# A change to a kernel

A Trainium2 kernel in Tile. Each change is traced through the code before it is run; then its result is given, and at the end why.

## The reference

~~~python
import jax, jax.numpy as jnp
from jax import lax
import numpy as np
D_MODEL = 1024
BATCH = 1
SEQ = 256
DEPTH = 2
D_POOL = D_MODEL // 2
POOL_WINDOWS = (2, 4, 8, 16)
N_POOL_GROUPS = len(POOL_WINDOWS)
POOL_GROUP = D_POOL // N_POOL_GROUPS
D_ATTN = D_MODEL // 2
HEAD_DIM = 64
N_HEADS = D_ATTN // HEAD_DIM
DILATED_PATTERNS = ((128, 1), (512, 4), (2048, 16))
Q_BLOCK = 128
D_IN = D_POOL + 3 * D_ATTN
D_FF = 2816
N_EXPERTS = 8
TOP_K = 2
D_FF_EXPERT = 3584
EPS = 1e-6
N_DENSE = (DEPTH + 1) // 2
N_MOE = DEPTH // 2
kernel_name = "hybrid_pool_dilated_attn_moe_block"
def rmsnorm(x, g):
    xf = x.astype(jnp.float32)
    y = xf * lax.rsqrt(jnp.mean(xf * xf, axis=-1, keepdims=True) + EPS)
    return (y * g.astype(jnp.float32)).astype(x.dtype)
def pool_mixer(u, w_pool, pool_scale):
    B, S, _ = u.shape
    uf = u.astype(jnp.float32)
    c = jnp.concatenate([jnp.zeros((B, 1, D_POOL), jnp.float32), jnp.cumsum(uf, axis=1)], axis=1)
    t = jnp.arange(S)
    diffs = []
    for gi, w in enumerate(POOL_WINDOWS):
        sl = slice(gi * POOL_GROUP, (gi + 1) * POOL_GROUP)
        cg = c[..., sl]
        lo = jnp.maximum(t + 1 - w, 0)
        win_sum = cg[:, 1:] - cg[:, lo]
        cnt = (t + 1 - lo).astype(jnp.float32)[None, :, None]
        diffs.append(win_sum / cnt - uf[..., sl])
    d = jnp.stack(diffs, axis=2).astype(u.dtype)
    z = jnp.einsum('bsgc,gce->bsge', d, w_pool).reshape(B, S, D_POOL)
    return rmsnorm(z, pool_scale)
def dilated_attention(q, k, v):
    B, H, S, Dh = q.shape
    nb = S // Q_BLOCK
    scale = HEAD_DIM ** -0.5
    qb = q.reshape(B, H, nb, Q_BLOCK, Dh).transpose(2, 0, 1, 3, 4)
    def block(args):
        bi, qblk = args
        pos = bi * Q_BLOCK + jnp.arange(Q_BLOCK)
        outs, lses = [], []
        for window, dil in DILATED_PATTERNS:
            n_keys = window // dil + 1
            kidx = pos[:, None] - dil * jnp.arange(n_keys)[None, :]
            valid = kidx >= 0
            kidx = jnp.maximum(kidx, 0)
            kg = k[:, :, kidx]
            vg = v[:, :, kidx]
            s = jnp.einsum('bhqd,bhqjd->bhqj', qblk, kg).astype(jnp.float32) * scale
            s = jnp.where(valid[None, None], s, -jnp.inf)
            m = jnp.max(s, axis=-1, keepdims=True)
            p = jnp.exp(s - m)
            den = jnp.sum(p, axis=-1, keepdims=True)
            o = jnp.einsum('bhqj,bhqjd->bhqd', p, vg.astype(jnp.float32)) / den
            outs.append(o)
            lses.append(m + jnp.log(den))
        wts = jax.nn.softmax(jnp.concatenate(lses, axis=-1), axis=-1)
        o = jnp.einsum('bhqp,pbhqd->bhqd', wts, jnp.stack(outs, axis=0))
        return o.astype(q.dtype)
    ob = lax.map(block, (jnp.arange(nb), qb))
    return ob.transpose(1, 2, 0, 3, 4).reshape(B, H, S, Dh)
def hybrid_mixer(h, w_in, w_pool, pool_scale, attn_gain, w_out):
    B, S, _ = h.shape
    proj = h @ w_in
    u = proj[..., :D_POOL]
    q, k, v = jnp.split(proj[..., D_POOL:], 3, axis=-1)
    to_heads = lambda t: t.reshape(B, S, N_HEADS, HEAD_DIM).transpose(0, 2, 1, 3)
    y_a = pool_mixer(u, w_pool, pool_scale)
    o = dilated_attention(to_heads(q), to_heads(k), to_heads(v))
    y_b = rmsnorm(o.transpose(0, 2, 1, 3).reshape(B, S, D_ATTN), attn_gain)
    return jnp.concatenate([y_a, y_b], axis=-1) @ w_out
def swiglu(h, wg, wu, wd):
    return (jax.nn.silu(h @ wg) * (h @ wu)) @ wd
def moe_swiglu(h, w_router, wg, wu, wd):
    B, S, D = h.shape
    xt = h.reshape(-1, D)
    logits = (xt @ w_router).astype(jnp.float32)
    top_v, top_i = lax.top_k(logits, TOP_K)
    gates = jax.nn.softmax(top_v, axis=-1)
    gate = jnp.sum(jax.nn.one_hot(top_i, N_EXPERTS, dtype=jnp.float32) * gates[..., None], axis=1)
    y = jnp.zeros_like(xt)
    for e in range(N_EXPERTS):
        y = y + gate[:, e:e + 1].astype(xt.dtype) * swiglu(xt, wg[e], wu[e], wd[e])
    return y.reshape(B, S, D)
def setup_inputs(seed: int = 0) -> dict:
    key = jax.random.key(seed)
    ks = jax.random.split(key, 20)
    f32 = jnp.float32
    nrm = lambda k, shape, fan_in: jax.random.normal(k, shape, f32) * (fan_in ** -0.5)
    gain = lambda k, shape: 1.0 + 0.05 * jax.random.normal(k, shape, f32)
    return {
        "x": jax.random.normal(ks[0], (BATCH, SEQ, D_MODEL), f32),
        "norm_mix": gain(ks[1], (DEPTH, D_MODEL)),
        "w_in": nrm(ks[2], (DEPTH, D_MODEL, D_IN), D_MODEL),
        "w_pool": nrm(ks[3], (DEPTH, N_POOL_GROUPS, POOL_GROUP, POOL_GROUP), POOL_GROUP),
        "pool_scale": gain(ks[4], (DEPTH, D_POOL)),
        "attn_gain": gain(ks[5], (DEPTH, D_ATTN)),
        "w_out": nrm(ks[6], (DEPTH, D_MODEL, D_MODEL), D_MODEL),
        "norm_ffn": gain(ks[7], (DEPTH, D_MODEL)),
        "ffn_wg": nrm(ks[8], (N_DENSE, D_MODEL, D_FF), D_MODEL),
        "ffn_wu": nrm(ks[9], (N_DENSE, D_MODEL, D_FF), D_MODEL),
        "ffn_wd": nrm(ks[10], (N_DENSE, D_FF, D_MODEL), D_FF),
        "w_router": nrm(ks[11], (N_MOE, D_MODEL, N_EXPERTS), D_MODEL),
        "moe_wg": nrm(ks[12], (N_MOE, N_EXPERTS, D_MODEL, D_FF_EXPERT), D_MODEL),
        "moe_wu": nrm(ks[13], (N_MOE, N_EXPERTS, D_MODEL, D_FF_EXPERT), D_MODEL),
        "moe_wd": nrm(ks[14], (N_MOE, N_EXPERTS, D_FF_EXPERT, D_MODEL), D_FF_EXPERT),
        "final_norm": gain(ks[15], (D_MODEL,)),
    }
def reference(x, norm_mix, w_in, w_pool, pool_scale, attn_gain, w_out, norm_ffn,
              ffn_wg, ffn_wu, ffn_wd, w_router, moe_wg, moe_wu, moe_wd, final_norm):
    for l in range(DEPTH):
        h = rmsnorm(x, norm_mix[l])
        x = x + hybrid_mixer(h, w_in[l], w_pool[l], pool_scale[l], attn_gain[l], w_out[l])
        h = rmsnorm(x, norm_ffn[l])
        if l % 2 == 0:
            i = l // 2
            x = x + swiglu(h, ffn_wg[i], ffn_wu[i], ffn_wd[i])
        else:
            i = l // 2
            x = x + moe_swiglu(h, w_router[i], moe_wg[i], moe_wu[i], moe_wd[i])
    return rmsnorm(x, final_norm)
_drawn_inputs = setup_inputs
def setup_inputs(seed=0):
    import zlib
    import numpy as np
    out = dict(_drawn_inputs(seed))
    spreads = {}
    factors = {}
    for name, (base, spread) in spreads.items():
        noise = np.random.default_rng([zlib.crc32(name.encode()), seed]).standard_normal(out[name].shape)
        drawn = base * np.exp(spread * noise) if base else spread * noise
        out[name] = __import__('jax').numpy.asarray(drawn.astype(out[name].dtype))
    for name, factor in factors.items():
        out[name] = (out[name] * factor).astype(out[name].dtype)
    return out
~~~

## The kernel

This version passes the check below. Parts that the changes do not touch are left out, as marked.

~~~python
from contextlib import ExitStack
import numpy as np
import concourse.bass as bass
import concourse.tile as tile
from concourse import mybir
from concourse.bass import ds
from concourse._compat import with_exitstack
F32 = mybir.dt.float32
F32R = mybir.dt.float32r
BF16 = mybir.dt.bfloat16
I32 = mybir.dt.int32
AF = mybir.ActivationFunctionType
ALU = mybir.AluOpType
AX = mybir.AxisListType
P = 128
SEQ = 256
NT = 2
D = 1024
NK = 8
DEPTH = 2
NH = 8
HD = 64
NG = 4
D_FF = 2816
NFU = D_FF // 256
NE = 8
D_FFE = 3584
NC_E = D_FFE // 512
EPS = 1e-6
NEG = -1e30
PIECE = 2048
VROW = NH * 65 + 64
PAD = 16
HALF = PIECE // 2
RAW_BUFS = 9
MORE_BUFS = 5
SPLIT_BUFS = 4
XG_BUFS = 8
G_MIX = 0
G_FFN = 16
G_POOL = 32
G_ATTN = 40
G_END = 48
C_ID = 0
C_GAIN = 128
C_CT = C_GAIN + G_END
C_BIAS = C_CT + 384
C_INV = C_BIAS + 384
C_TRI = C_INV + 64
C_TIE = C_TRI + 128
C_FIN = C_CT
C_IOTA = C_FIN + D
C_END = C_IOTA + 128
@with_exitstack
def hybrid_kernel(ctx: ExitStack, tc: tile.TileContext, x_d, cst_d, fin_d, router_d,
                  wpool_d, win_d, wout_d, ffn_d, moe_d, out_d):
    nc = tc.nc
    const = ctx.enter_context(tc.tile_pool(name="const", bufs=1))
    ring = ctx.enter_context(tc.tile_pool(name="ring", bufs=RAW_BUFS))
    small = ctx.enter_context(tc.tile_pool(name="small", bufs=2))
    work = ctx.enter_context(tc.tile_pool(name="work", bufs=2))
    ps = ctx.enter_context(tc.tile_pool(name="ps", bufs=2, space=bass.MemoryType.PSUM))
    xs = const.tile([P, NT, D], F32, name="xs")
    cst = const.tile([P, C_END], F32, name="cst")
    router = const.tile([P, NK, NE], F32, name="router")
# ... lines 66 to 69 left out
    ident = cst[:, C_ID:C_ID + P]
    junk = const.tile([P, 512], BF16, name="junk")
    half = const.tile([P, 1], F32, name="half")
# ... lines 73 to 76 left out
    def nm(s):
        uid[0] += 1
        return f"{s}_{uid[0]}"
    def bank(tag, bufs):
        return ps.tile([P, 512], F32, tag=tag, name=nm("ps" + tag), bufs=bufs)
    def bank_a():
        return bank("A", 4)
    def bank_s():
        return bank("S", 2)
    def bank_t():
        return bank("T", 2)
    more = []
    turn = [0]
    def raw_tile():
        i = turn[0]
        turn[0] += 1
        if more and i % (RAW_BUFS + MORE_BUFS) >= RAW_BUFS:
            return more[0].tile([P, PIECE], F32, tag="more", name=nm("raw"), bufs=MORE_BUFS)
        return ring.tile([P, PIECE], F32, tag="raw", name=nm("raw"), bufs=RAW_BUFS)
    class Split:
        def __init__(self, src, eng=None):
            raw = raw_tile()
            nc.sync.dma_start(raw, src)
            self.parts = []
            for i in range(2):
                hi = ring.tile([P, HALF], F32R, tag="hi", name=nm("hi"), bufs=SPLIT_BUFS)
                lo = ring.tile([P, HALF], F32R, tag="lo", name=nm("lo"), bufs=SPLIT_BUFS)
                part = raw[:, i * HALF:(i + 1) * HALF]
                nc.scalar.activation(hi, part, AF.Copy)
                (eng or nc.vector).tensor_tensor(lo, part, hi.bitcast(F32), op=ALU.subtract)
                self.parts.append((hi, lo))
        def at(self, c0, n):
            i, c = divmod(c0, HALF)
            return tuple(v[:, c:c + n] for v in self.parts[i])
    stage = Split
    def mm3(out, x, w, first, last, x_moves=False):
        for i, (a, b) in enumerate(((x[0], w[0]), (x[1], w[0]), (x[0], w[1]))):
            lhs, rhs = (b, a) if x_moves else (a, b)
            nc.tensor.matmul(out, lhs, rhs, start=first and i == 0, stop=last and i == 2)
    def sumsq(ss, i, src, n):
        nc.scalar.activation(junk, src, AF.Square, scale=n ** -0.5, accum_out=ss[:, i:i + 1])
    def rstd_to(out, ss, parts):
        mean = small.tile([P, 1], F32, tag="mean", name=nm("mean"), bufs=4)
        if parts == 2:
            nc.vector.tensor_scalar(mean, ss[:, 0:1], ss[:, 1:2], EPS, op0=ALU.add, op1=ALU.add)
        else:
            nc.vector.tensor_scalar(mean, ss[:, 0:1], EPS, None, op0=ALU.add)
        nc.gpsimd.tensor_tensor(out, mean, half, op=ALU.pow)
    def new_ss():
        return small.tile([P, 2], F32, tag="ss", name=nm("ss"), bufs=4)
    def split_evac(hi, lo, src, g):
        if g is None:
            nc.scalar.activation(hi, src, AF.Copy)
            nc.vector.tensor_tensor(lo, src, hi.bitcast(F32), op=ALU.subtract)
        else:
            nc.scalar.activation(hi, src, AF.Copy, scale=g)
            nc.vector.scalar_tensor_tensor(lo, src, g, hi.bitcast(F32), op0=ALU.mult, op1=ALU.subtract)
    def gain(base, k):
        return gains[:, base + k:base + k + 1]
    def turned(src, nk, hi, lo, k0, t, gbase):
        for kb in range(0, nk, 4):
            pt = bank_t()
            for k in range(4):
                nc.tensor.transpose(pt[:, k * P:(k + 1) * P], src[:, (kb + k) * P:(kb + k + 1) * P], ident)
            for k in range(4):
                split_evac(hi[:, k0 + kb + k, t * P:(t + 1) * P], lo[:, k0 + kb + k, t * P:(t + 1) * P],
                           pt[:, k * P:(k + 1) * P], gain(gbase, kb + k))
    class Norm:
        def __init__(self):
            self.r = small.tile([P, NT], F32, tag="r", name=nm("r"), bufs=2)
        def of(self, t):
            return self.r[:, t:t + 1]
        def add(self, t, acc, prev):
            for nb in range(2):
                v = xs[:, t, nb * 512:(nb + 1) * 512]
                if prev is None:
                    nc.vector.tensor_tensor(v, v, acc[nb, t], op=ALU.add)
                else:
                    nc.vector.scalar_tensor_tensor(v, acc[nb, t], prev.of(t), v, op0=ALU.mult, op1=ALU.add)
        def stats(self, t):
            ss = new_ss()
            for nb in range(2):
                sumsq(ss, nb, xs[:, t, nb * 512:(nb + 1) * 512], D)
            rstd_to(self.of(t), ss, 2)
        def spread(self, pool):
            bank = bank_t()
            one = pool.tile([P, P], F32, tag="one", name=nm("one"), bufs=1)
            nc.gpsimd.memset(one, 1.0)
            for t in range(NT):
                diag = pool.tile([P, P], F32, tag="diag", name=nm("diag"), bufs=2)
                nc.vector.tensor_scalar(diag, ident, self.of(t), None, op0=ALU.mult)
                nc.tensor.matmul(bank[:, t * P:(t + 1) * P], one, diag, start=True, stop=True)
            bc = pool.tile([P, SEQ], F32, tag="rbc", name=nm("rbc"), bufs=1)
            nc.vector.tensor_copy(bc, bank[:, 0:SEQ])
            return bc.unsqueeze(1).to_broadcast([P, 2, SEQ])
    def tok(hi, lo, k, t):
        return hi[:, k, t * P:(t + 1) * P], lo[:, k, t * P:(t + 1) * P]
    def hpair(pool):
        return (pool.tile([P, NK, SEQ], F32R, tag="hh", name=nm("hh"), bufs=2),
                pool.tile([P, NK, SEQ], F32R, tag="hl", name=nm("hl"), bufs=2))
    def mixer(l, pool, norm, hh, hl):
        wpool = pool.tile([P, NG, P], F32, tag="wpool", name=nm("wpool"), bufs=1)
        va = pool.tile([P, NT, VROW], F32, tag="va", name=nm("va"), bufs=1)
        nc.gpsimd.memset(va, 1.0)
        up = pool.tile([P, NG, PAD + SEQ], F32, tag="up", name=nm("up"), bufs=1)
        nc.gpsimd.memset(up[:, :, 0:PAD], 0.0)
        qT = pool.tile([P, 4, SEQ], F32, tag="qT", name=nm("qT"), bufs=1)
        kT = pool.tile([P, 4, SEQ], F32, tag="kT", name=nm("kT"), bufs=1)
        def proj_t(piece, evac):
            w = stage(win_d[l, piece])
            pb = bank_a()
            for cb in range(2):
                for k in range(NK):
                    mm3(pb[:, cb * 256:(cb + 1) * 256], (hh[:, k, :], hl[:, k, :]), w.at(k * 256 + cb * P, P),
                        k == 0, k == NK - 1, x_moves=True)
            evac(pb.rearrange("p (c t) -> p c t", c=2))
        def scores(h):
# ... lines 194 to 200 left out
            m = small.tile([P, 2], F32, tag="m", name=nm("m"), bufs=4)
            nc.vector.tensor_reduce(m[:, 0:1], sb[:, 0:128], axis=AX.X, op=ALU.max)
            nc.vector.tensor_reduce(m[:, 1:2], sb[:, 128:384], axis=AX.X, op=ALU.max)
            nm_ = small.tile([P, 2], F32, tag="nm", name=nm("nm"), bufs=4)
            nc.vector.tensor_tensor(nm_, m, negr, op=ALU.mult)
            p = pool.tile([P, 512], F32, tag="p", name=nm("p"), bufs=4)
# ... lines 207 to 222 left out
        identb = pool.tile([P, P], BF16, tag="identb", name=nm("identb"), bufs=1)
        nc.vector.tensor_copy(identb, ident)
        biasb = pool.tile([P, 384], BF16, tag="biasb", name=nm("biasb"), bufs=1)
        nc.vector.tensor_copy(biasb, cst[:, C_BIAS:C_BIAS + 384])
        negr = small.tile([P, NT], F32, tag="negr", name=nm("negr"), bufs=2)
# ... lines 228 to 235 left out
        y = [pool.tile([P, D], F32, tag="xn", name=nm("y"), bufs=2) for t in range(NT)]
        for h in range(NH):
# ... lines 238 to 241 left out
            pm = pool.tile([P, 384], F32, tag="pm", name=nm("pm"), bufs=2)
# ... lines 243 to 247 left out
            rd = small.tile([P, 2], F32, tag="rd", name=nm("rd"), bufs=4)
# ... lines 249 to 253 left out
        yh, yl = hpair(pool)
        dT = up[:, :, PAD:]
        def y_part(k0, t, src, gbase):
            part = y[t][:, k0 * P:k0 * P + 512]
            ss = new_ss()
            sumsq(ss, 0, src, 512)
            r = small.tile([P, 1], F32, tag="ry", name=nm("ry"), bufs=4)
            rstd_to(r, ss, 1)
            nc.vector.tensor_scalar(part, src, r, None, op0=ALU.mult)
            turned(part, 4, yh, yl, k0, t, gbase)
        for g2 in range(2):
# ... lines 265 to 267 left out
            for step in range(2 * g2 + 2):
# ... lines 269 to 271 left out
                nxt = pool.tile([P, 2, PAD + SEQ], F32, tag=f"win{step % 2}", name=nm("win"), bufs=1)
# ... lines 273 to 279 left out
                head = pool.tile([P, PAD], F32, tag="head", name=nm("head"), bufs=2)
# ... lines 281 to 288 left out
        def out_proj(kh, nb, t, w):
            for k in range(4):
                kk = 4 * kh + k
                mm3(acc[nb, t], tok(yh, yl, kk, t), w.at(k * 512, 512), kk == 4, kk == 3)
# ... lines 293 to 298 left out
        for nb in range(2):
# ... lines 300 to 304 left out
    def dense_ffn(l, i, pool, norm, hh, hl):
        acc = {(nb, t): bank_a() for t in range(NT) for nb in range(2)}
        def gated(a, ub):
            nc.vector.tensor_tensor(a, a, ub, op=ALU.mult)
            return a
        def a_tile(n):
            return work.tile([P, 512], F32, tag="a", name=nm("a"), bufs=2)[:, 0:n]
        def parted(a):
            ah = pool.tile([P, 512], F32R, tag="p", name=nm("ah"), bufs=4)
            al = pool.tile([P, 512], F32R, tag="p", name=nm("al"), bufs=4)
            split_evac(ah, al, a, None)
            return ah, al
# ... lines 317 to 332 left out
        def up_unit(j):
# ... lines 334 to 346 left out
            return parted(gated(a, banks[1]))
        def down_part(j, parts, w, t):
            for kk in range(2):
                c = kk * 256 + t * P
                for nb in range(2):
                    mm3(acc[nb, t], (parts[0][:, c:c + P], parts[1][:, c:c + P]), w.at(kk * D + nb * 512, 512),
                        j == 0 and kk == 0, j == NFU - 1 and kk == 1)
        prev = first_unit()
# ... lines 355 to 363 left out
        last = [(NFU - 2 + n, (prev, parts)[n], stage(ffn_d[i, NFU - 2 + n, 2])) for n in range(2)]
        return acc, lambda t: [down_part(j, p, w, t) for j, p, w in last]
    def handover(pool, gbase, acc=None, close=None, prev=None):
        norm = Norm()
        hh, hl = hpair(pool)
        for t in range(NT):
            if close is not None:
                close(t)
                norm.add(t, acc, prev)
            turned(xs[:, t, :], NK, hh, hl, 0, t, gbase)
            norm.stats(t)
        return norm, hh, hl
    def moe(l, pool, acc, close):
        hnh = pool.tile([P, NT, D], F32R, tag="hnh", name="hnh", bufs=1)
        hnl = pool.tile([P, NT, D], F32R, tag="hnl", name="hnl", bufs=1)
        logits = pool.tile([P, NT, NE], F32, tag="logits", name="logits", bufs=1)
        sel = pool.tile([P, NT, NE], BF16, tag="sel", name="sel", bufs=1)
        tie = cst[:, C_TIE:C_TIE + 64].rearrange("p (e j) -> p e j", j=NE)
        norm = Norm()
        grouter = pool.tile([P, NK, NE], F32, tag="grouter", name="grouter", bufs=1)
        nc.vector.tensor_tensor(grouter, router, gains[:, G_FFN + l * NK:G_FFN + (l + 1) * NK].unsqueeze(2)
                                .to_broadcast([P, NK, NE]), op=ALU.mult)
        trib = pool.tile([P, P], BF16, tag="trib", name="trib", bufs=1)
        nc.gpsimd.tensor_copy(trib, cst[:, C_TRI:C_TRI + P])
        oneb = pool.tile([P, P], BF16, tag="oneb", name="oneb", bufs=1)
        nc.gpsimd.memset(oneb, 1.0)
        def route(t):
            xn = xs[:, t, :]
            lb = bank_s()
            for kb in range(0, NK, 4):
# ... lines 394 to 396 left out
                hk = work.tile([P, 512], F32, tag="a", name=nm("hk"), bufs=2)
# ... lines 398 to 405 left out
            lt = pool.tile([NE, P], F32, tag="lt", name=nm("lt"), bufs=2)
# ... lines 407 to 413 left out
            gt = pool.tile(shape, F32, tag="gt", name=nm("gt"), bufs=2)
            eq = pool.tile(shape, F32, tag="eq", name=nm("eq"), bufs=2)
# ... lines 416 to 419 left out
            rank = pool.tile([P, NE], F32, tag="rank", name=nm("rank"), bufs=2)
# ... lines 421 to 423 left out
        for t in range(NT):
            close(t)
            norm.add(t, acc, None)
            route(t)
        cb = bank_s()
        nc.tensor.matmul(cb[:, 0:8], trib, sel[:, 0, :], start=True, stop=True)
        nc.tensor.matmul(cb[:, 8:16], oneb, sel[:, 0, :], start=True, stop=False)
        nc.tensor.matmul(cb[:, 8:16], trib, sel[:, 1, :], start=False, stop=True)
        slot = pool.tile([P, NT, NE], F32, tag="slot", name="slot", bufs=1)
        nc.vector.tensor_tensor(slot, sel, cb[:, 0:16].rearrange("p (t e) -> p t e", e=NE), op=ALU.mult)
        def dispatch(pm, ns):
            xg = []
            for k in range(NK):
                gb = bank_t()
                n = 0
                for part in (hnh, hnl):
                    for t in range(NT):
                        nc.tensor.matmul(gb[:, 0:ns * P], part[:, t, k * P:(k + 1) * P], pm[:, t, 0:ns * P],
                                         start=n == 0, stop=n == 3)
                        n += 1
                xh = pool.tile([P, 2 * P], F32R, tag="xh", name=nm("xh"), bufs=XG_BUFS)
                xl = pool.tile([P, 2 * P], F32R, tag="xl", name=nm("xl"), bufs=XG_BUFS)
                split_evac(xh[:, 0:ns * P], xl[:, 0:ns * P], gb[:, 0:ns * P], gain(G_FFN + l * NK, k))
                xg.append((xh, xl))
            rb = bank_t()
            for col in range(ns):
                for t in range(NT):
                    nc.tensor.matmul(rb[:, col:col + 1], pm[:, t, col * P:(col + 1) * P].bitcast(F32), norm.of(t),
                                     start=t == 0, stop=t == NT - 1)
            rslot = pool.tile([P, 2], F32, tag="rslot", name=nm("rslot"), bufs=2)
            nc.vector.tensor_copy(rslot[:, 0:ns], rb[:, 0:ns])
            return xg, rslot
        def slot_mask(pm, t, col, slot_col):
            nc.vector.tensor_scalar(pm[:, t, col * P:(col + 1) * P], cst[:, C_IOTA:C_IOTA + P],
                                    slot_col, None, op0=ALU.is_equal)
        def combine(y, pm, col, gate_col, last=False):
            tb = bank_t()
            for t in range(NT):
                nc.tensor.transpose(tb[:, t * P:(t + 1) * P], pm[:, t, col * P:(col + 1) * P].bitcast(F32), ident)
            pT = pool.tile([P, NT * P], F32R, tag="pT", name=nm("pT"), bufs=1)
            nc.vector.tensor_copy(pT, tb[:, 0:NT * P])
            for nb in range(2):
                if last and nb:
                    yh, yl = [work.tile([P, 512], F32R, tag="a", name=nm("y"), bufs=2) for i in range(2)]
                else:
                    yh = pool.tile([P, 512], F32R, tag="ah", name=nm("yh"), bufs=1)
                    yl = pool.tile([P, 512], F32R, tag="al", name=nm("yl"), bufs=1)
                split_evac(yh, yl, y[nb], None)
                for t in range(NT):
                    sb = bank_t()
                    nc.tensor.matmul(sb, pT[:, t * P:(t + 1) * P], yh, start=True, stop=False)
                    nc.tensor.matmul(sb, pT[:, t * P:(t + 1) * P], yl, start=False, stop=True)
                    xv = xs[:, t, nb * 512:(nb + 1) * 512]
                    nc.vector.scalar_tensor_tensor(xv, sb, gate_col(t), xv, op0=ALU.mult, op1=ALU.add)
                    if last and nb:
                        final_stats(t)
        def up_chunk(src, xg, col, eng=None):
            pb = bank_a()
            for i in range(2):
                w = stage(src(i), eng)
                for k in range(4):
                    x = tuple(v[:, col * P:(col + 1) * P] for v in xg[4 * i + k])
                    mm3(pb, x, w.at(k * 512, 512), i == 0 and k == 0, i == 1 and k == 3)
            return pb
        def act_chunk(gb, ub, r):
            a = work.tile([P, 512], F32, tag="a", name=nm("a"), bufs=2)
            nc.scalar.activation(a, gb, AF.Silu, scale=r)
            nc.vector.tensor_tensor(a, a, ub, op=ALU.mult)
            return a
        def turn_chunk(a):
            tb = bank_t()
            for j in range(4):
                nc.tensor.transpose(tb[:, j * P:(j + 1) * P], a[:, j * P:(j + 1) * P], ident)
            ah = pool.tile([P, 512], F32R, tag="ah", name=nm("ah"), bufs=1)
            al = pool.tile([P, 512], F32R, tag="al", name=nm("al"), bufs=1)
            split_evac(ah, al, tb, None)
            return ah, al
        def down_chunk(src, y, ah, al, first, last):
            for i in range(2):
                w = stage(src(4 + i))
                for kk in range(2):
                    j = 2 * i + kk
                    for nb in range(2):
                        mm3(y[nb], (ah[:, j * P:(j + 1) * P], al[:, j * P:(j + 1) * P]),
                            w.at(kk * D + nb * 512, 512), first and j == 0, last and j == 3)
        prev = None
        def flush():
            nonlocal prev
            if prev is None:
                return
            a, src, c, y, done = prev
            ah, al = turn_chunk(a)
            down_chunk(src, y, ah, al, c == 0, c == NC_E - 1)
            if done is not None:
                done()
            prev = None
        def expert(e_src, xg, rslot, col, done):
            nonlocal prev
            y = None
            for c in range(NC_E):
                src = lambda i, c=c: e_src(c, i)
                gb = up_chunk(src, xg, col, nc.gpsimd if prev is None else None)
                turned = None
                if prev is not None:
                    turned = turn_chunk(prev[0])
                ub = up_chunk(lambda i, s=src: s(2 + i), xg, col)
                a = act_chunk(gb, ub, rslot[:, col:col + 1])
                if prev is not None:
                    _, psrc, pc, py, pdone = prev
                    down_chunk(psrc, py, *turned, pc == 0, pc == NC_E - 1)
                    if pdone is not None:
                        pdone()
                if c == 0:
                    y = [bank_s() for nb in range(2)]
                prev = (a, src, c, y, (lambda y=y: done(y)) if c == NC_E - 1 else None)
        def open_pair(ep):
            pm = pool.tile([P, NT, 2 * P], F32R, tag="pm", name=nm("pm"), bufs=2)
            for t in range(NT):
                for col in range(2):
                    slot_mask(pm, t, col, slot[:, t, 2 * ep + col:2 * ep + col + 1])
            return pm, *dispatch(pm, 2)
        pair = open_pair(0)
        nb_ = bank_t()
        for t in range(NT):
            nc.tensor.matmul(nb_[:, 0:NE], oneb, sel[:, t, :], start=t == 0, stop=t == NT - 1)
        most = pool.tile([P, 1], F32, tag="most", name="most", bufs=1)
        nc.vector.tensor_reduce(most, nb_[:, 0:NE], axis=AX.X, op=ALU.max)
        most_i = pool.tile([P, 1], I32, tag="most_i", name="most_i", bufs=1)
        nc.vector.tensor_copy(most_i, most)
        counts = pool.tile([P, NE], F32, tag="counts", name="counts", bufs=1)
        nc.vector.tensor_copy(counts, nb_[:, 0:NE])
        gate = pool.tile([P, NT, NE], F32, tag="gate", name="gate", bufs=1)
        mx = pool.tile([P, NT], F32, tag="mx", name="mx", bufs=1)
        nc.vector.tensor_reduce(mx, logits, axis=AX.X, op=ALU.max)
        dif = pool.tile([P, NT, NE], F32, tag="dif", name="dif", bufs=1)
# ... lines 559 to 561 left out
        den = pool.tile([P, NT], F32, tag="den", name="den", bufs=1)
        nc.vector.tensor_reduce(den, dif, axis=AX.X, op=ALU.add)
        rden = pool.tile([P, NT], F32, tag="rden", name="rden", bufs=1)
        nc.vector.reciprocal(rden, den)
        nc.vector.tensor_tensor(rden, rden, norm.r, op=ALU.mult)
        nc.vector.tensor_tensor(gate, dif, rden.unsqueeze(2).to_broadcast([P, NT, NE]), op=ALU.mult)
        nc.gpsimd.dma_start(fin, fin_d.partition_broadcast(P))
        for ep in range(NE // 2):
            pm, xg, rslot = pair if ep == 0 else open_pair(ep)
            for col in range(2):
                e = 2 * ep + col
                expert(lambda c, i, e=e: moe_d[e, c, i], xg, rslot, col,
                       lambda y, pm=pm, col=col, e=e: combine(y, pm, col, lambda t: gate[:, t, e:e + 1],
                                                                  last=e == NE - 1))
        flush()
        n_most = nc.values_load(most_i[0:1, 0:1], min_val=0, max_val=SEQ,
                                skip_runtime_bounds_check_because="a count of the 256 tokens")
        with tc.If(n_most > P):
            with tc.For_i(0, NE) as e:
                cnt = small.tile([P, 1], I32, tag="cnt", name="cnt")
# ... lines 582 to 584 left out
                with tc.If(n_e > P):
                    sg_ = small.tile([P, 2, NT], F32, tag="slot_gate", name="slot_gate")
                    for t in range(NT):
                        nc.vector.tensor_scalar(sg_[:, 0, t:t + 1], slot[:, t, ds(e, 1)], float(P), None, op0=ALU.subtract)
                        nc.vector.tensor_copy(sg_[:, 1, t:t + 1], gate[:, t, ds(e, 1)])
                    pm = pool.tile([P, NT, 2 * P], F32R, tag="pm", name="pm_over", bufs=2)
                    for t in range(NT):
                        slot_mask(pm, t, 0, sg_[:, 0, t:t + 1])
                    xg, rslot = dispatch(pm, 1)
                    expert(lambda c, i: moe_d[ds(e, 1), c, i].rearrange("a p d -> p (a d)"), xg, rslot, 0,
                           lambda y: combine(y, pm, 0, lambda t: sg_[:, 1, t:t + 1]))
                    flush()
            for t in range(NT):
                final_stats(t)
    fin = cst[:, C_FIN:C_FIN + D]
    rfin = const.tile([P, NT], F32, name="rfin")
    def final_stats(t):
        ss = new_ss()
        for nb in range(2):
            sumsq(ss, nb, xs[:, t, nb * 512:(nb + 1) * 512], D)
        rstd_to(rfin[:, t:t + 1], ss, 2)
    with tc.tile_pool(name="dense", bufs=2) as pool:
# ... lines 607 to 612 left out
    with tc.tile_pool(name="moe", bufs=2, reuse_waits="tile") as pool, \
            tc.tile_pool(name="more", bufs=MORE_BUFS, reuse_waits="tile") as extra:
        more.append(extra)
        moe(1, pool, acc, close)
    with tc.tile_pool(name="fin", bufs=4) as pool:
        for t in range(NT):
            for nb in range(2):
                cols = slice(nb * 512, (nb + 1) * 512)
                o = pool.tile([P, 512], F32, tag="o", name=nm("o"))
# ... lines 622 to 624 left out
def _constants():
    c = np.zeros((P, C_END), np.float32)
    i = np.arange(P)
    c[:, C_ID:C_ID + P] = np.eye(P)
    def mult(q, k):
        d = q - k
        n = (d <= 128).astype(np.int64) + (d % 4 == 0) + (d % 16 == 0)
        return np.where(d >= 0, n, 0)
# ... lines 633 to 643 left out
def _by_k(w, k0, nk, c0, ncol):
    return w[k0 * P:(k0 + nk) * P, c0:c0 + ncol].reshape(nk, P, ncol).transpose(1, 0, 2).reshape(P, nk * ncol)
def _layout(a):
    f = {n: np.asarray(v) for n, v in a.items()}
    cols = lambda v: v.reshape(-1, P).T
# ... lines 649 to 672 left out
    cst = _constants()
# ... lines 674 to 686 left out
def kernel(**inputs):
# ... lines 688 to 691 left out
    for name, v in _layout(inputs).items():
        v = np.ascontiguousarray(v)
        arrays[f"in_{name}"] = v
        args.append(nc.dram_tensor(f"in_{name}", v.shape, mybir.dt.from_np(v.dtype), kind="ExternalInput").ap())
    args.append(nc.dram_tensor("out", (SEQ, D), F32, kind="ExternalOutput").ap())
# ... lines 697 to 701 left out
~~~

## The check

Each version is built for the chip and then run in the instruction-level simulator with its race detector on. The run must end, and the outputs must be finite and agree with the reference within bounds. A version can fail by a data race, a semaphore race, a deadlock, NaN or inf, wrong values, a read of memory that it has not written, or a refusal by the build. The simulator fills memory that was never written with NaN and refuses most reads of bytes that still belong to an earlier tile. Tile gives a tile its slot at its first write; tiles of one tag take their slots in the order in which the code first writes them, while other ready work may be reordered; a deadlock over slots is found when the kernel is built.

## Change 1, to the kernel above

~~~diff
--- before.py
+++ after.py
@@ -11,6 +11,7 @@
 I32 = mybir.dt.int32
 AF = mybir.ActivationFunctionType
 ALU = mybir.AluOpType
+EngineType = mybir.EngineType
 AX = mybir.AxisListType
 P = 128
 SEQ = 256
@@ -36,6 +37,7 @@
 MORE_BUFS = 5
 SPLIT_BUFS = 4
 XG_BUFS = 8
+LOOKAHEAD = 3
 G_MIX = 0
 G_FFN = 16
 G_POOL = 32
@@ -94,17 +96,20 @@
             return more[0].tile([P, PIECE], F32, tag="more", name=nm("raw"), bufs=MORE_BUFS)
         return ring.tile([P, PIECE], F32, tag="raw", name=nm("raw"), bufs=RAW_BUFS)
     class Split:
-        def __init__(self, src, eng=None):
-            raw = raw_tile()
-            nc.sync.dma_start(raw, src)
-            self.parts = []
-            for i in range(2):
-                hi = ring.tile([P, HALF], F32R, tag="hi", name=nm("hi"), bufs=SPLIT_BUFS)
-                lo = ring.tile([P, HALF], F32R, tag="lo", name=nm("lo"), bufs=SPLIT_BUFS)
-                part = raw[:, i * HALF:(i + 1) * HALF]
-                nc.scalar.activation(hi, part, AF.Copy)
-                (eng or nc.vector).tensor_tensor(lo, part, hi.bitcast(F32), op=ALU.subtract)
-                self.parts.append((hi, lo))
+        def __init__(self, src, whole=True):
+            self.raw = raw_tile()
+            nc.sync.dma_start(self.raw, src)
+            self.parts = [None, None]
+            if whole:
+                for i in range(2):
+                    self.part(i)
+        def part(self, i):
+            hi = ring.tile([P, HALF], F32R, tag="hi", name=nm("hi"), bufs=SPLIT_BUFS)
+            lo = ring.tile([P, HALF], F32R, tag="lo", name=nm("lo"), bufs=SPLIT_BUFS)
+            v = self.raw[:, i * HALF:(i + 1) * HALF]
+            nc.scalar.activation(hi, v, AF.Copy)
+            nc.vector.tensor_tensor(lo, v, hi.bitcast(F32), op=ALU.subtract)
+            self.parts[i] = (hi, lo)
         def at(self, c0, n):
             i, c = divmod(c0, HALF)
             return tuple(v[:, c:c + n] for v in self.parts[i])
@@ -431,118 +436,195 @@
         nc.tensor.matmul(cb[:, 8:16], trib, sel[:, 1, :], start=False, stop=True)
         slot = pool.tile([P, NT, NE], F32, tag="slot", name="slot", bufs=1)
         nc.vector.tensor_tensor(slot, sel, cb[:, 0:16].rearrange("p (t e) -> p t e", e=NE), op=ALU.mult)
-        def dispatch(pm, ns):
-            xg = []
-            for k in range(NK):
-                gb = bank_t()
-                n = 0
-                for part in (hnh, hnl):
+        def slot_mask(pm, t, col, slot_col):
+            return nc.vector.tensor_scalar(pm[:, t, col * P:(col + 1) * P], cst[:, C_IOTA:C_IOTA + P],
+                                           slot_col, None, op0=ALU.is_equal)
+        class Dispatch:
+            def __init__(self, pm, ns):
+                self.pm, self.n = pm, ns * P
+                self.xg = []
+                self.banks = {}
+                self.rslot = pool.tile([P, 2], F32, tag="rslot", name=nm("rslot"), bufs=2)
+            def gather(self, j):
+                bank = self.banks[j] = bank_a()
+                for i in range(2):
+                    k = 2 * j + i
+                    n = 0
+                    for part in (hnh, hnl):
+                        for t in range(NT):
+                            nc.tensor.matmul(bank[:, i * 256:i * 256 + self.n], part[:, t, k * P:(k + 1) * P],
+                                             self.pm[:, t, 0:self.n], start=n == 0, stop=n == 3)
+                            n += 1
+            def evac(self, j):
+                bank = self.banks.pop(j)
+                for i in range(2):
+                    xh = pool.tile([P, 2 * P], F32R, tag="xh", name=nm("xh"), bufs=XG_BUFS)
+                    xl = pool.tile([P, 2 * P], F32R, tag="xl", name=nm("xl"), bufs=XG_BUFS)
+                    split_evac(xh[:, 0:self.n], xl[:, 0:self.n], bank[:, i * 256:i * 256 + self.n],
+                               gain(G_FFN + l * NK, 2 * j + i))
+                    self.xg.append((xh, xl))
+            def gather_scale(self):
+                self.rb = bank_t()
+                for col in range(self.n // P):
                     for t in range(NT):
-                        nc.tensor.matmul(gb[:, 0:ns * P], part[:, t, k * P:(k + 1) * P], pm[:, t, 0:ns * P],
-                                         start=n == 0, stop=n == 3)
-                        n += 1
-                xh = pool.tile([P, 2 * P], F32R, tag="xh", name=nm("xh"), bufs=XG_BUFS)
-                xl = pool.tile([P, 2 * P], F32R, tag="xl", name=nm("xl"), bufs=XG_BUFS)
-                split_evac(xh[:, 0:ns * P], xl[:, 0:ns * P], gb[:, 0:ns * P], gain(G_FFN + l * NK, k))
-                xg.append((xh, xl))
-            rb = bank_t()
-            for col in range(ns):
+                        nc.tensor.matmul(self.rb[:, col:col + 1], self.pm[:, t, col * P:(col + 1) * P].bitcast(F32),
+                                         norm.of(t), start=t == 0, stop=t == NT - 1)
+            def evac_scale(self):
+                nc.vector.tensor_copy(self.rslot[:, 0:self.n // P], self.rb[:, 0:self.n // P])
+            def whole(self):
+                for j in range(NK // 2):
+                    self.gather(j)
+                    self.evac(j)
+                self.gather_scale()
+                self.evac_scale()
+                return self
+        class Job:
+            def __init__(self, src, dsp, col, gate_col, last=False):
+                self.src, self.dsp, self.col, self.gate_col, self.last = src, dsp, col, gate_col, last
+                self.y = None
+            def turn_mask(self):
+                self.tb = bank_t()
                 for t in range(NT):
-                    nc.tensor.matmul(rb[:, col:col + 1], pm[:, t, col * P:(col + 1) * P].bitcast(F32), norm.of(t),
-                                     start=t == 0, stop=t == NT - 1)
-            rslot = pool.tile([P, 2], F32, tag="rslot", name=nm("rslot"), bufs=2)
-            nc.vector.tensor_copy(rslot[:, 0:ns], rb[:, 0:ns])
-            return xg, rslot
-        def slot_mask(pm, t, col, slot_col):
-            nc.vector.tensor_scalar(pm[:, t, col * P:(col + 1) * P], cst[:, C_IOTA:C_IOTA + P],
-                                    slot_col, None, op0=ALU.is_equal)
-        def combine(y, pm, col, gate_col, last=False):
-            tb = bank_t()
-            for t in range(NT):
-                nc.tensor.transpose(tb[:, t * P:(t + 1) * P], pm[:, t, col * P:(col + 1) * P].bitcast(F32), ident)
-            pT = pool.tile([P, NT * P], F32R, tag="pT", name=nm("pT"), bufs=1)
-            nc.vector.tensor_copy(pT, tb[:, 0:NT * P])
-            for nb in range(2):
-                if last and nb:
+                    nc.tensor.transpose(self.tb[:, t * P:(t + 1) * P],
+                                        self.dsp.pm[:, t, self.col * P:(self.col + 1) * P].bitcast(F32), ident)
+            def evac_mask(self):
+                self.pT = pool.tile([P, NT * P], F32R, tag="pT", name=nm("pT"), bufs=1)
+                nc.scalar.activation(self.pT, self.tb[:, 0:NT * P], AF.Copy)
+            def evac_y(self, nb):
+                if self.last and nb:
                     yh, yl = [work.tile([P, 512], F32R, tag="a", name=nm("y"), bufs=2) for i in range(2)]
                 else:
                     yh = pool.tile([P, 512], F32R, tag="ah", name=nm("yh"), bufs=1)
                     yl = pool.tile([P, 512], F32R, tag="al", name=nm("yl"), bufs=1)
-                split_evac(yh, yl, y[nb], None)
+                split_evac(yh, yl, self.y[nb], None)
+                self.yh, self.yl = yh, yl
+            def scatter(self, nb):
+                self.banks = []
                 for t in range(NT):
-                    sb = bank_t()
-                    nc.tensor.matmul(sb, pT[:, t * P:(t + 1) * P], yh, start=True, stop=False)
-                    nc.tensor.matmul(sb, pT[:, t * P:(t + 1) * P], yl, start=False, stop=True)
-                    xv = xs[:, t, nb * 512:(nb + 1) * 512]
-                    nc.vector.scalar_tensor_tensor(xv, sb, gate_col(t), xv, op0=ALU.mult, op1=ALU.add)
-                    if last and nb:
-                        final_stats(t)
-        def up_chunk(src, xg, col, eng=None):
-            pb = bank_a()
-            for i in range(2):
-                w = stage(src(i), eng)
-                for k in range(4):
-                    x = tuple(v[:, col * P:(col + 1) * P] for v in xg[4 * i + k])
-                    mm3(pb, x, w.at(k * 512, 512), i == 0 and k == 0, i == 1 and k == 3)
-            return pb
-        def act_chunk(gb, ub, r):
-            a = work.tile([P, 512], F32, tag="a", name=nm("a"), bufs=2)
-            nc.scalar.activation(a, gb, AF.Silu, scale=r)
-            nc.vector.tensor_tensor(a, a, ub, op=ALU.mult)
-            return a
-        def turn_chunk(a):
-            tb = bank_t()
-            for j in range(4):
-                nc.tensor.transpose(tb[:, j * P:(j + 1) * P], a[:, j * P:(j + 1) * P], ident)
-            ah = pool.tile([P, 512], F32R, tag="ah", name=nm("ah"), bufs=1)
-            al = pool.tile([P, 512], F32R, tag="al", name=nm("al"), bufs=1)
-            split_evac(ah, al, tb, None)
-            return ah, al
-        def down_chunk(src, y, ah, al, first, last):
-            for i in range(2):
-                w = stage(src(4 + i))
-                for kk in range(2):
-                    j = 2 * i + kk
-                    for nb in range(2):
-                        mm3(y[nb], (ah[:, j * P:(j + 1) * P], al[:, j * P:(j + 1) * P]),
-                            w.at(kk * D + nb * 512, 512), first and j == 0, last and j == 3)
-        prev = None
-        def flush():
-            nonlocal prev
-            if prev is None:
-                return
-            a, src, c, y, done = prev
-            ah, al = turn_chunk(a)
-            down_chunk(src, y, ah, al, c == 0, c == NC_E - 1)
-            if done is not None:
-                done()
-            prev = None
-        def expert(e_src, xg, rslot, col, done):
-            nonlocal prev
-            y = None
-            for c in range(NC_E):
-                src = lambda i, c=c: e_src(c, i)
-                gb = up_chunk(src, xg, col, nc.gpsimd if prev is None else None)
-                turned = None
-                if prev is not None:
-                    turned = turn_chunk(prev[0])
-                ub = up_chunk(lambda i, s=src: s(2 + i), xg, col)
-                a = act_chunk(gb, ub, rslot[:, col:col + 1])
-                if prev is not None:
-                    _, psrc, pc, py, pdone = prev
-                    down_chunk(psrc, py, *turned, pc == 0, pc == NC_E - 1)
-                    if pdone is not None:
-                        pdone()
-                if c == 0:
-                    y = [bank_s() for nb in range(2)]
-                prev = (a, src, c, y, (lambda y=y: done(y)) if c == NC_E - 1 else None)
-        def open_pair(ep):
-            pm = pool.tile([P, NT, 2 * P], F32R, tag="pm", name=nm("pm"), bufs=2)
-            for t in range(NT):
-                for col in range(2):
-                    slot_mask(pm, t, col, slot[:, t, 2 * ep + col:2 * ep + col + 1])
-            return pm, *dispatch(pm, 2)
-        pair = open_pair(0)
+                    b = bank_a()
+                    nc.tensor.matmul(b, self.pT[:, t * P:(t + 1) * P], self.yh, start=True, stop=False)
+                    nc.tensor.matmul(b, self.pT[:, t * P:(t + 1) * P], self.yl, start=False, stop=True)
+                    self.banks.append(b)
+            def add(self, nb, t):
+                xv = xs[:, t, nb * 512:(nb + 1) * 512]
+                nc.vector.scalar_tensor_tensor(xv, self.banks[t], self.gate_col(t), xv, op0=ALU.mult, op1=ALU.add)
+                if self.last and nb:
+                    final_stats(t)
+        class Chunk:
+            def __init__(self, job, c):
+                self.job, self.c = job, c
+            def silu(self):
+                self.a = work.tile([P, 512], F32, tag="a", name=nm("a"), bufs=2)
+                nc.scalar.activation(self.a, self.g, AF.Silu, scale=self.job.dsp.rslot[:, self.job.col:self.job.col + 1])
+            def gate_up(self):
+                nc.vector.tensor_tensor(self.a, self.a, self.u, op=ALU.mult)
+            def turn(self):
+                self.tb = bank_t()
+                for j in range(4):
+                    nc.tensor.transpose(self.tb[:, j * P:(j + 1) * P], self.a[:, j * P:(j + 1) * P], ident)
+            def evac(self):
+                self.ah = pool.tile([P, 512], F32R, tag="ah", name=nm("ah"), bufs=1)
+                self.al = pool.tile([P, 512], F32R, tag="al", name=nm("al"), bufs=1)
+                split_evac(self.ah, self.al, self.tb, None)
+            def up(self, kind, h, w):
+                if h == 0:
+                    setattr(self, kind, bank_a())
+                cols = slice(self.job.col * P, (self.job.col + 1) * P)
+                for i in range(2):
+                    k = 2 * h + i
+                    mm3(getattr(self, kind), tuple(v[:, cols] for v in self.job.dsp.xg[k]),
+                        tuple(v[:, i * 512:(i + 1) * 512] for v in w), k == 0, k == NK - 1)
+            def down(self, h, w):
+                if self.job.y is None:
+                    self.job.y = [bank_s() for nb in range(2)]
+                c = slice(h * P, (h + 1) * P)
+                for nb in range(2):
+                    mm3(self.job.y[nb], (self.ah[:, c], self.al[:, c]), tuple(v[:, nb * 512:(nb + 1) * 512] for v in w),
+                        self.c == 0 and h == 0, self.c == NC_E - 1 and h == 3)
+        def run(jobs, next_pair):
+            chunks = [Chunk(job, c) for job in jobs for c in range(NC_E)]
+            steps, base = [], []
+            for n in range(len(chunks) + 1):
+                base.append(len(steps))
+                if n < len(chunks):
+                    steps += [("g", n, h) for h in range(4)] + [("u", n, h) for h in range(4)]
+                if n:
+                    steps += [("d", n - 1, h) for h in range(4)]
+            end = len(steps)
+            before, after = {}, {}
+            def at(s, f, *a):
+                before.setdefault(s, []).append((f, a))
+            def then(s, f, *a):
+                after.setdefault(s, []).append((f, a))
+            for n, ch in enumerate(chunks):
+                b, nx, job = base[n], base[n + 1], ch.job
+                final = n == len(chunks) - 1
+                if ch.c == 3:
+                    then(b + 1, job.turn_mask)
+                    at(b + 2, job.evac_mask)
+                at(b + 4, ch.silu)
+                at(b + 8, ch.gate_up)
+                if final:
+                    then(b + 9, ch.turn)
+                    at(b + 10, ch.evac)
+                else:
+                    then(nx + 3, ch.turn)
+                    at(nx + 5, ch.evac)
+                if ch.c == NC_E - 1 and not final:
+                    e0 = base[n + 2]
+                    at(e0, job.evac_y, 0)
+                    then(e0 + 1, job.scatter, 0)
+                    at(e0 + 2, job.evac_y, 1)
+                    at(e0 + 3, job.add, 0, 0)
+                    at(e0 + 4, job.add, 0, 1)
+                    then(e0 + 3, job.scatter, 1)
+                    at(e0 + 6, job.add, 1, 0)
+                    at(e0 + 7, job.add, 1, 1)
+                    if job.col == 1:
+                        for i in range(4):
+                            at(b + i, next_pair, job, i)
+                        for j in range(4):
+                            then(b + 7 + j, lambda j=j, job=job: job.next.gather(j))
+                            at(b + 8 + j, lambda j=j, job=job: job.next.evac(j))
+                        then(b + 11, lambda job=job: job.next.gather_scale())
+                        at(b + 12, lambda job=job: job.next.evac_scale())
+            parts = {}
+            def split(s):
+                kind, n, h = steps[s]
+                if h % 2 == 0:
+                    i = {"g": 0, "u": 2, "d": 4}[kind] + h // 2
+                    parts[s] = parts[s + 1] = Split(chunks[n].job.src(chunks[n].c, i), whole=False)
+                parts[s].part(h % 2)
+            for s in range(LOOKAHEAD):
+                split(s)
+            for s in range(end):
+                if s + LOOKAHEAD < end:
+                    split(s + LOOKAHEAD)
+                for f, a in before.get(s, ()):
+                    f(*a)
+                kind, n, h = steps[s]
+                w = parts.pop(s).parts[h % 2]
+                if kind == "d":
+                    chunks[n].down(h, w)
+                else:
+                    chunks[n].up(kind, h, w)
+                for f, a in after.get(s, ()):
+                    f(*a)
+            job = jobs[-1]
+            for nb in range(2):
+                job.evac_y(nb)
+                job.scatter(nb)
+                for t in range(NT):
+                    job.add(nb, t)
+        def new_mask():
+            return pool.tile([P, NT, 2 * P], F32R, tag="pm", name=nm("pm"), bufs=2)
+        def mask_part(pm, ep, i):
+            t, col = divmod(i, 2)
+            return slot_mask(pm, t, col, slot[:, t, 2 * ep + col:2 * ep + col + 1])
+        pm0 = new_mask()
+        for i in range(4):
+            masked = mask_part(pm0, 0, i)
+        pair = Dispatch(pm0, 2).whole()
         nb_ = bank_t()
         for t in range(NT):
             nc.tensor.matmul(nb_[:, 0:NE], oneb, sel[:, t, :], start=t == 0, stop=t == NT - 1)
@@ -566,14 +648,18 @@
         nc.vector.tensor_tensor(rden, rden, norm.r, op=ALU.mult)
         nc.vector.tensor_tensor(gate, dif, rden.unsqueeze(2).to_broadcast([P, NT, NE]), op=ALU.mult)
         nc.gpsimd.dma_start(fin, fin_d.partition_broadcast(P))
-        for ep in range(NE // 2):
-            pm, xg, rslot = pair if ep == 0 else open_pair(ep)
-            for col in range(2):
-                e = 2 * ep + col
-                expert(lambda c, i, e=e: moe_d[e, c, i], xg, rslot, col,
-                       lambda y, pm=pm, col=col, e=e: combine(y, pm, col, lambda t: gate[:, t, e:e + 1],
-                                                                  last=e == NE - 1))
-        flush()
+        jobs = []
+        for e in range(NE):
+            jobs.append(Job(lambda c, i, e=e: moe_d[e, c, i], pair if e < 2 else None, e % 2,
+                            lambda t, e=e: gate[:, t, e:e + 1], last=e == NE - 1))
+        def next_pair(job, i):
+            ep = jobs.index(job) // 2 + 1
+            if i == 0:
+                job.next = Dispatch(new_mask(), 2)
+                jobs[2 * ep].dsp = jobs[2 * ep + 1].dsp = job.next
+            mask_part(job.next.pm, ep, i)
+        with tc.manual_schedule(engines={EngineType.PE, EngineType.DVE, EngineType.Activation}):
+            run(jobs, next_pair)
         n_most = nc.values_load(most_i[0:1, 0:1], min_val=0, max_val=SEQ,
                                 skip_runtime_bounds_check_because="a count of the 256 tokens")
         with tc.If(n_most > P):
@@ -590,10 +676,9 @@
                     pm = pool.tile([P, NT, 2 * P], F32R, tag="pm", name="pm_over", bufs=2)
                     for t in range(NT):
                         slot_mask(pm, t, 0, sg_[:, 0, t:t + 1])
-                    xg, rslot = dispatch(pm, 1)
-                    expert(lambda c, i: moe_d[ds(e, 1), c, i].rearrange("a p d -> p (a d)"), xg, rslot, 0,
-                           lambda y: combine(y, pm, 0, lambda t: sg_[:, 1, t:t + 1]))
-                    flush()
+                    over = Dispatch(pm, 1).whole()
+                    run([Job(lambda c, i: moe_d[ds(e, 1), c, i].rearrange("a p d -> p (a d)"), over, 0,
+                             lambda t: sg_[:, 1, t:t + 1])], None)
             for t in range(NT):
                 final_stats(t)
     fin = cst[:, C_FIN:C_FIN + D]
~~~

### Trace

1. Hunks in order.
 - `EngineType = mybir.EngineType` and `LOOKAHEAD = 3`: names only.
 - `Split`: `eng` becomes `whole`. `part(i)` writes one `hi`/`lo` pair (4 slots each). The raw DMA stays on `nc.sync`.
 - `Dispatch`: gathers move from tag T to tag A, two k blocks per bank. Tags `xh`/`xl` (8) and `rslot` (2); `rb` stays on T.
 - `Job`: mask transpose (T), `pT` (1 slot) now written by ScalarE, `evac_y` on `ah`/`al` (1 slot each), scatter banks on A.
 - `Chunk`: g and u banks (A), `a` (2), turn bank (T), `ah`/`al`, y banks (S, 2).
 - `run`: step table with hooks. The main call runs under `tc.manual_schedule` for PE, DVE and Activation; the overflow call runs without it.

2. Weight indexing. The old up path used `stage(src(i))` and `w.at(k * 512, 512)` against `xg[4 * i + k]`. The new step h takes piece `h // 2`, part `h % 2`, columns `i*512`, with `k = 2 * h + i`. For h=3, i=1: piece 1, part 1, columns 512..1023, k=7. The old form gives i=1, k=3, offset 1536, which is part 1, column 512, and `xg[7]`: equal. Down with h=3: piece 4+1, part 1, `ah` columns 384..511. The old form has j=3 and `w.at(D + nb*512)`: equal. The start flag is set at k=0 or (c=0, h=0), the stop flag at k=7 or (c=6, h=3), once per bank.

3. Do the step numbers hold at the edges? base is 0, 8, 20, 32, ..., so base[n] = 12n-4 for n≥1. There are 56 chunks, base[55]=656, base[56]=668, end=672. The highest `base[n + 2]` read is for n=48, and 50 ≤ 56. The final chunk's hooks at 656+10 lie below 672. In the overflow call of 7 chunks, only c=6 is final, so `next_pair=None` is never called.

4. `hi`/`lo` slots. Steps 0..2 are split first; at step s, `split(s + LOOKAHEAD)` writes part s+3 while s, s+1, s+2 are pending: four tiles. Part s+3 reuses the slot of part s-1, whose matmuls precede it in code. At s=0, part 3 takes the fourth free slot. `parts[s + 1]` is set at even h and popped only at step s+1, so `parts[s].part(1)` finds its object. The last trips add none. No cycle.

5. Raw tiles: each is released after its two parts. Pieces rotate over 9+5 slots, and at most about two are held by unfinished splits in code order. The DMA writes `self.raw` in full before either half is read.

6. Tag A, ordinary chunk at b: g first written at b, read by `silu` before b+4; u first written at b+4, read by `gate_up` before b+8. At a pair end, `gather(0)` follows step b+7 with u still live; `evac(0)` comes at b+8, after `gate_up` in the same list. Gathers 1..3 each see the previous one evacuated at the following hook. At most two are live.

7. Tag A at e0 = base[n+2]: g at e0, two scatter banks after e0+1, adds at e0+3 and e0+4, two more after e0+3. Could the fifth tile block PE for ever? With strict rotation the fifth takes g's slot and waits for `silu`, which comes in the e0+4 hook. `silu` needs g complete (step e0+3, earlier on PE), and the split ahead of it on ScalarE needs only the slot of step e0+3's part. ScalarE can reach it, so PE proceeds. u at e0+4 then needs the first scatter bank, already read by `add(0, 0)` at e0+3.

8. Tag T: `turn_mask` after b+1 and read at b+2; turn after b+3 and read at b+5; `gather_scale` after b+11 and read at b+12. One live at a time. Tag S: the next job's y starts at e0+8, after `evac_y(1)` at e0+2.

9. `ah`/`al`, one slot each, in an ordinary chunk: `evac` at nx+5 = base[n+1]+5, while d(n-1) ended at base[n]+11. At a job end: `evac_y(0)` at e0 follows d(n); `scatter(0)`, `evac_y(1)` and `scatter(1)` finish by e0+3; the next `evac` is at e0+5. In `after[e0+3]`, scatter 1 was inserted before the next chunk's turn. Consistent.

10. The final chunk differs: `at(b + 10, ch.evac)` with b=656, while d(54) occupies steps 664..667. The hook before 666 writes a new `ah` while steps 666 and 667 still read the old one, through `chunks[n].down`. Is that a cycle? ScalarE waits for step 667 on PE. Steps 666 and 667 need parts split in iterations 663 and 664, y banks already held, and the old `ah`. The turn after 665 is already in front of them and needs `gate_up` from 664. The split for 669 precedes the hook, and 668 was split at 665. So PE reaches 667 without any later ScalarE or VectorE work, the slot frees, and `evac` proceeds before step 668 reads it. The two objects have separate fields, so 666 and 667 read chunk 54's tile. This holds if the named engines each follow code order; a single order across engines is not printed.

11. Dispatch reuse. New `xh` tiles are first written at b+8, after the last up step b+7 of the pair's second expert. The new `rslot` is written at b+12, before the next `silu` at b+16. New `pm` at b..b+3 uses the second slot; the older pair's last mask read was `turn_mask` at c=3 of its second job. `job.next` is created at i=0 and installed for both later jobs before their steps; index 1, 3, 5 gives ep 1, 2, 3. `pT` is rewritten at c=3 of a job, while the previous job scatters at c=1.

12. Paired groups in one gather bank: the second `start` clears the bits of the bank. The Trainium skill's PSUM page says bits are cleared, not data. The first 256 columns have finished accumulating, so they keep their values. ScalarE reading one half while VectorE reads the other would be a bank collision, but Tile orders same-bank pairs of different engines.

13. Operands: ScalarE may read PSUM and write SBUF; `pT` holds zeros and ones, which Copy preserves. The GpSimd subtract is replaced by VectorE with both inputs in SBUF at partition 0. `a`: silu(n) at b+4 follows turn(n-1) after b+3, so two slots suffice. The last `evac_y(1)` takes two `a` tiles after the final turn. `final_stats(t)` follows `add(1, t)`, with both halves of xs updated.

14. Unseen code: the tile pools do not grow. Hidden uses of `stage` in `dense_ffn` and related lines are not judged; printed calls pass only a source.

15. Forecast: no fault found. The riskiest access is the final `ah` write before 666, closed by steps 666 and 667 needing only parts made by `split(s + LOOKAHEAD)` at 663 and 664. The residual risk is how the builder treats that early request. A pass is expected.

Verdict before the run: it passes the check (chance of passing: 77 in 100).

### Result

The version gave wrong values.

~~~text
output 0 (1, 256, 1024): relative error 1.548e-01 (under 2e-2 is asked for); farthest at (0, 153, 407): -1.002498984336853 for 0.4486728608608246
~~~

## Trying a fix

The message reports relative error 1.548e-01 against a bound of 2e-2, worst at token 153, column 407: `t` 1, `nb` 0. In `run`, `then(e0 + 3, job.scatter, 1)` runs after step e0+3, before the hooks of e0+4. `Job.scatter` begins with `self.banks = []`, so `at(e0 + 4, job.add, 0, 1)` reads `self.banks[1]` of the second scatter: columns 512 to 1023 of the expert's output are added to columns 0 to 511 of tokens 128 to 255, and the right bank is never read. Experts 0 to 6 do this; the closing loop handles expert 7 in order. A repair can call that add before the list is replaced. Moving it to e0+3 also puts both reads ahead of the new banks; a list per half would leave the older bank held longer.

~~~diff
--- before.py
+++ after.py
@@ -577,5 +577,5 @@
                     at(e0 + 2, job.evac_y, 1)
                     at(e0 + 3, job.add, 0, 0)
-                    at(e0 + 4, job.add, 0, 1)
+                    at(e0 + 3, job.add, 0, 1)
                     then(e0 + 3, job.scatter, 1)
                     at(e0 + 6, job.add, 1, 0)
~~~

Both adds of half 0 now use the list made after e0+1, and `scatter` replaces it only after e0+3. VectorE waits for matmuls already ahead on PE, so no cycle arises. With g, four scatter banks and u on the four slots of tag A, both old banks have their reads in code before the new pair. The remaining risk is a smaller numeric fault that this error hid, perhaps around the early `ah` write in the final chunk; a pass is likely. Chance of passing: 92 in 100.

The patched version passed the check.

The run confirms that moving `job.add, 0, 1` to e0+3 cures the wrong values; the patched version was not run on a chip. The move keeps the interleaving of the change and gives up only the one-step spacing between the two adds of half 0. `scatter` still rebinds `self.banks`, so correctness still rests on hook order; a store keyed by `nb` and `t` would remove that dependence.

## Why change 1 failed

The deciding rule comes from the code alone: an instruction takes its operand when Python emits it, and Tile then orders that operand's accesses. An attribute rebound, to a bank already written in code, before its reader is called gives a correctly synchronised instruction on the wrong bank, so the race detector shows nothing, and here the slots did not either. Before the change, the local `sb` in `combine` was consumed in the loop trip that made it. A chip would compute the same wrong sum (not run).

The trace in hindsight. Step 7 went wrong. It listed "two scatter banks after e0+1, adds at e0+3 and e0+4, two more after e0+3", which is the failing order. It then asked only whether slots of tag A could block PE, and assumed that each add still names the bank its scatter made. Reading `self.banks = []` and `self.banks[t]` against that list would have shown the fault before any run.

Step 13's check of `final_stats(t)` holds: among the jobs only the last one calls it, and the adds of that job run in order in the closing loop. Step 15's "no fault found" rests on step 7, and the riskiest access it names, the final `ah` write, was not the fault.

Step 10 named a possible early request for `ah` and closed it; the patched version keeps those lines unchanged and passes. The step numbers in steps 3 and 10 recount correctly.

To carry over. When straight-line code is turned into hooks that run at numbered steps, list for each attribute on the shared object every write and read in hook order, and check that no call rebinds it before the last reader of the value it then holds, apart from whether the tile slots suffice.
